# A change to a kernel

A Trainium2 kernel in Tile. Each change is traced through the code before it is run; then its result is given, and at the end why.

## The inputs

From the reference program:

~~~python
D_MODEL = 2048
BATCH = 1
SEQ = 256
DEPTH = 2
HEAD_DIM = 128
CHUNK = 128
QB = 128
N_A_GROUPS = 8
A_WIDTH = N_A_GROUPS * HEAD_DIM
N_B_HEADS = 8
DILATED_CONFIGS = ((128, 1), (512, 4), (2048, 16))
N_B_GROUPS = len(DILATED_CONFIGS)
B_WIDTH = N_B_HEADS * HEAD_DIM
MIX_WIDTH = A_WIDTH + B_WIDTH
IN_WIDTH = 2 * A_WIDTH + N_B_GROUPS * B_WIDTH + 2 * B_WIDTH
D_FF = -(-8 * D_MODEL // (3 * 256)) * 256
ROPE_THETA = 10000.0
EPS = 1e-6
kernel_name = "hybrid_gmlp_dilated_attn_block"
_drawn_inputs = setup_inputs
def setup_inputs(seed: int = 0) -> dict:
    key = jax.random.key(seed)
    ks = jax.random.split(key, 17)
    f32 = jnp.float32
    nrm = lambda k, shape, scale: jax.random.normal(k, shape, f32) * scale
    gain = lambda k, shape: 1.0 + 0.02 * jax.random.normal(k, shape, f32)
    return {
        "x": jax.random.normal(ks[0], (BATCH, SEQ, D_MODEL), f32),
        "mix_norm": gain(ks[1], (DEPTH, D_MODEL)),
        "w_in": nrm(ks[2], (DEPTH, D_MODEL, IN_WIDTH), D_MODEL ** -0.5),
        "a_ln_g": gain(ks[3], (DEPTH, N_A_GROUPS, HEAD_DIM)),
        "a_ln_b": nrm(ks[4], (DEPTH, N_A_GROUPS, HEAD_DIM), 0.02),
        "a_w_s": nrm(ks[5], (DEPTH, N_A_GROUPS, CHUNK, CHUNK), CHUNK ** -0.5),
        "a_b_s": gain(ks[6], (DEPTH, N_A_GROUPS, CHUNK)),
        "q_norm": gain(ks[7], (DEPTH, HEAD_DIM)),
        "k_norm": gain(ks[8], (DEPTH, HEAD_DIM)),
        "a_out_norm": gain(ks[9], (DEPTH, A_WIDTH)),
        "b_out_norm": gain(ks[10], (DEPTH, B_WIDTH)),
        "w_out": nrm(ks[11], (DEPTH, MIX_WIDTH, D_MODEL), MIX_WIDTH ** -0.5),
        "ffn_norm": gain(ks[12], (DEPTH, D_MODEL)),
        "w_gate": nrm(ks[13], (DEPTH, D_MODEL, D_FF), D_MODEL ** -0.5),
        "w_up": nrm(ks[14], (DEPTH, D_MODEL, D_FF), D_MODEL ** -0.5),
        "w_down": nrm(ks[15], (DEPTH, D_FF, D_MODEL), D_FF ** -0.5),
    }
def setup_inputs(seed=0):
    import zlib
    import numpy as np
    out = dict(_drawn_inputs(seed))
    spreads = {}
    factors = {'a_ln_g': 7.763,
     'a_ln_b': 7.719,
     'a_b_s': 4.954,
     'q_norm': 5.402,
     'k_norm': 5.722,
     'a_out_norm': 3.857,
     'b_out_norm': 3.748,
     'ffn_norm': 3.88}
    for name, (base, spread) in spreads.items():
        noise = np.random.default_rng([zlib.crc32(name.encode()), seed]).standard_normal(out[name].shape)
        drawn = base * np.exp(spread * noise) if base else spread * noise
        out[name] = __import__('jax').numpy.asarray(drawn.astype(out[name].dtype))
    for name, factor in factors.items():
        out[name] = (out[name] * factor).astype(out[name].dtype)
    return out
~~~

## The kernel

This version passes the check below. Lines that stand in the diff are not repeated here, as marked.

~~~python
from contextlib import ExitStack
import concourse.bass as bass
import concourse.tile as tile
from concourse import mybir
from concourse._compat import with_exitstack
from concourse.masks import make_identity
F32 = mybir.dt.float32
F32R = mybir.dt.float32r
BF16 = mybir.dt.bfloat16
ACTF = mybir.ActivationFunctionType
ALU = mybir.AluOpType
P = 128
D = 2048
SEQ = 256
NT = SEQ // P
DEPTH = 2
KD = D // P
NG = 8
NH = 8
HH = 4
W = 512
D_FF = 5632
NFF = D_FF // W
KFF = D_FF // P
A_WIDTH = 1024
DIL = ((128, 1), (512, 4), (2048, 16))
NQ = len(DIL)
EPS = 1e-6
BIG = 1e30
KC = 2
RAW_BUFS = 5
W_BUFS = 4
# ... lines 33 to 38 stand in the diff
        self.kts = kts
        self.operand = operand
        self.done = done
@with_exitstack
# ... lines 43 to 48 stand in the diff
    w_p = ctx.enter_context(tc.tile_pool(name="w_p", bufs=W_BUFS))
    tmp = ctx.enter_context(tc.tile_pool(name="tmp", bufs=5))
    st_p = ctx.enter_context(tc.tile_pool(name="st_p", bufs=32))
    mm_p = ctx.enter_context(tc.tile_pool(name="mm_p", bufs=4, space=PSUM))
    sc_p = ctx.enter_context(tc.tile_pool(name="sc_p", bufs=1, space=PSUM))
    sd_p = ctx.enter_context(tc.tile_pool(name="sd_p", bufs=2, space=PSUM))
    def slot(shape, dtype, name):
        return gen.tile(shape, dtype, tag="g", name=name)
    def t2(name, shape=(P, W), dtype=F32):
        return tmp.tile(list(shape), dtype, tag="t2", name=name)
    def stat(name, shape):
        return st_p.tile(list(shape), F32, tag="st", name=name)
    def side(name, shape=(P, 2, SEQ)):
        return sd_p.tile(list(shape), F32, tag="sd", name=name)
    ident = const.tile([P, P], F32, name="ident")
    mhalf = const.tile([P, 16], F32, name="mhalf")
    junk = const.tile([P, W], BF16, name="junk")
    masks = const.tile([P, NQ, P + SEQ], BF16, name="masks")
    cs = const.tile([P, 2, NT, P], F32, name="cs")
    mixg = const.tile([P, DEPTH, KD], F32, name="mixg")
    ffng = const.tile([P, DEPTH, KD], F32, name="ffng")
    aog = const.tile([P, DEPTH, NG], F32, name="aog")
    bog = const.tile([P, DEPTH, NH], F32, name="bog")
# ... lines 72 to 123 stand in the diff
    layers = [Layer() for _ in range(DEPTH)]
    for l, L in enumerate(layers):
        L.l = l
        L.xT = {}
        L.fT = {}
        L.aT = {}
# ... lines 130 to 136 stand in the diff
            hi, lo = table[kt // 4]
            sl = slice(t * P, (t + 1) * P)
            return hi[:, kt % 4, sl], lo[:, kt % 4, sl]
        return get
# ... lines 141 to 246 stand in the diff
                lambda t: b_out[:, t, :], lambda hi, lo: L.bT.__setitem__(half, (hi, lo)),
                lambda k: bog[:, L.l, half * HH + k:half * HH + k + 1], "bT")
        return job
    def attn_unit(L, half, h, t, left):
# ... lines 251 to 350 stand in the diff
                lambda k: aog[:, L.l, blk * HH + k:blk * HH + k + 1], "aT")
            if blk == 1:
                L.r_a = row_scale(L.ass, 2, 1024, f"ra{L.l}")
        return job
# ... lines 355 to 363 stand in the diff
        if j == D // W - 1:
# ... lines 365 to 377 stand in the diff
                yield from x_columns(
                    j, L.fss, L.fT, lambda k: ffng[:, L.l, k:k + 1], scale_done)
# ... lines 380 to 415 stand in the diff
            yield from x_columns(j, N.xss, N.xT, lambda k: mixg[:, N.l, k:k + 1], scale_done)
        return job
    blocks = []
    for l, L in enumerate(layers):
        L.xss = const.tile([P, NT, 4], F32, name=f"xss{l}")
        L.fss = const.tile([P, NT, 4], F32, name=f"fss{l}")
        L.ass = const.tile([P, NT, 2], F32, name=f"ass{l}")
        L.bss = const.tile([P, NT, 2], F32, name=f"bss{l}")
        kd = list(range(KD))
        order = []
        for half in range(2):
            order.append((10 + half, qk_done(L, half, "k")))
            for g in range(NQ):
                order.append((4 + 2 * g + half, qk_done(L, half, g)))
            order.append((12 + half, v_done(L, half)))
        for blk in range(2):
            order.append((2 + blk, gv_done(L, blk)))
            order.append((blk, gu_done(L, blk)))
        for j, done in order:
            blocks.append(Block(aps["w_in"][l, j], kd, operand(L.xT), done))
        blocks[-len(order)].first = L
        for j, part in ((0, "b"), (1, "b"), (0, "a"), (1, "a"), (2, "b"), (2, "a"), (3, "b"), (3, "a")):
            kts = list(range(8)) if part == "a" else list(range(8, 16))
            tab = operand(L.aT if part == "a" else L.bT)
            blocks.append(Block(
                aps["w_out"][l, j], kts, (lambda kt, t, tab=tab: tab(kt % 8, t)), wout_done(L, j, part)))
        for j in range(NFF):
            blocks.append(Block(aps["w_gate"][l, j], kd, operand(L.fT), gate_done(L, j)))
            blocks.append(Block(aps["w_up"][l, j], kd, operand(L.fT), up_done(L, j)))
        for j in range(D // W):
            blocks.append(Block(aps["w_down"][l, j], list(range(KFF)), operand(L.hT), down_done(L, j)))
    chunks = []
    for b in blocks:
        for i in range(0, len(b.kts), KC):
            chunks.append((b, b.kts[i]))
    raw_t = {}
    split_t = {}
    n_dma = [0]
    n_split = [0]
    def dma_to(i):
        while n_dma[0] <= min(i, len(chunks) - 1):
            b, kt = chunks[n_dma[0]]
            r = raw_p.tile([P, KC, W], F32, tag="raw", name="raw")
            nc.sync.dma_start(out=r, in_=b.src[kt // KC])
            raw_t[n_dma[0]] = r
            n_dma[0] += 1
    def split_to(i):
        while n_split[0] <= min(i, len(chunks) - 1):
            n = n_split[0]
            dma_to(n)
# ... lines 466 to 473 stand in the diff
        nc.sync.dma_start(out=mixg, in_=aps["mix_norm"])
        stage = []
        for j in range(4):
            a = slot([P, 4, SEQ], F32, "xstage")
            nc.sync.dma_start(out=a, in_=aps["xT"][j])
            stage.append(a)
            dma_to(j)
        for j in range(4):
            hi = slot([P, 4, SEQ], F32R, "xTh")
            lo = slot([P, 4, SEQ], F32R, "xTl")
            for k in range(4):
                split_scaled(
# ... lines 486 to 513 stand in the diff
            first = getattr(b, "first", None)
            if first is not None:
                add(layer_consts(first))
            Z = [mm_p.tile([P, W], F32, tag="mm", name=f"Z{t}") for t in range(NT)]
            for n, kt in enumerate(b.kts):
                if n % KC == 0:
                    split_to(c + SPLIT_AHEAD)
                    dma_to(c + DMA_AHEAD)
                    wh, wl = split_t.pop(c)
                    c += 1
                k = n % KC
                for t in range(NT):
                    hi, lo = b.operand(kt, t)
                    nc.tensor.matmul(out=Z[t], lhsT=hi, rhs=wh[:, k, :], start=n == 0, stop=False)
# ... lines 528 to 539 stand in the diff
    a = a.reshape(l, k // (P * KC), KC, P, n // W, W)
    return np.ascontiguousarray(a.transpose(0, 4, 1, 3, 2, 5))
def _constants():
    import ml_dtypes
    import numpy as np
    f = np.float32
    pos = np.arange(SEQ, dtype=f)
    inv = f(1.0) / (f(10000.0) ** (np.arange(0, P, 2, dtype=f) / f(P)))
    ang = (pos[:, None] * inv[None, :]).astype(f)
    cos, sin = np.cos(ang).astype(f), np.sin(ang).astype(f)
    cs = np.stack([np.concatenate([cos, cos], 1), np.concatenate([-sin, sin], 1)])
    cs = np.ascontiguousarray(cs.reshape(2, NT, P, P).transpose(2, 0, 1, 3))
    d = np.arange(SEQ)[:, None] - np.arange(SEQ)[None, :]
    m = np.stack([(d >= 0) & (d % r == 0) & (d <= w) for w, r in DIL], 1)
    m = np.where(m, f(0), f(BIG))
    m = np.concatenate([m[:P, :, :P], m[P:, :, :]], 2)
    return cs, m.astype(ml_dtypes.bfloat16)
def kernel(**inputs):
    import numpy as np
    import concourse.bacc as bacc
    from concourse.bass_utils import run_bass_kernel_spmd
    a = {k: np.asarray(v) for k, v in inputs.items()}
    x = a["x"].reshape(SEQ, D)
    def per_row(g):
        return np.ascontiguousarray(g.reshape(DEPTH, -1, P).transpose(2, 0, 1))
    def with_swap(g):
        h = P // 2
        return np.ascontiguousarray(
            np.stack([g, np.concatenate([g[:, h:], g[:, :h]], 1)], 1)).reshape(DEPTH, 2 * P)
    cs, masks = _constants()
    arrays = {
        "x": np.ascontiguousarray(x),
        "xT": np.ascontiguousarray(x.T.reshape(4, 4, P, SEQ).transpose(0, 2, 1, 3)),
        "mix_norm": per_row(a["mix_norm"]),
        "ffn_norm": per_row(a["ffn_norm"]),
        "a_out_norm": per_row(a["a_out_norm"]),
        "b_out_norm": per_row(a["b_out_norm"]),
        "a_b_s": per_row(a["a_b_s"]),
        "a_ln_g": a["a_ln_g"].reshape(DEPTH, A_WIDTH),
        "a_ln_b": a["a_ln_b"].reshape(DEPTH, A_WIDTH),
        "a_w_s": np.ascontiguousarray(a["a_w_s"].transpose(0, 3, 1, 2)),
        "q_norm": with_swap(a["q_norm"]),
        "k_norm": with_swap(a["k_norm"]),
        "w_in": _lay_w(a["w_in"]),
        "w_out": _lay_w(a["w_out"]),
        "w_gate": _lay_w(a["w_gate"]),
        "w_up": _lay_w(a["w_up"]),
        "w_down": _lay_w(a["w_down"]),
        "cs": cs,
        "masks": masks,
    }
    nc = bacc.Bacc("TRN2", target_bir_lowering=False, num_devices=1)
    aps, feed = {}, {}
    for name, arr in arrays.items():
        feed[f"in_{name}"] = arr
        aps[name] = nc.dram_tensor(
            f"in_{name}", arr.shape, mybir.dt.from_np(arr.dtype), kind="ExternalInput").ap()
    aps["out"] = nc.dram_tensor("out_0", (SEQ, D), F32, kind="ExternalOutput").ap()
    with tile.TileContext(nc) as tc:
        trunk_kernel(tc, aps)
    res = run_bass_kernel_spmd(nc, [feed], core_ids=[0])
    return res.results[0]["out_0"].reshape(1, SEQ, D)
~~~

## The check

Each version is built for the chip and then run in the instruction-level simulator with its race detector on. The run must end, and the outputs must be finite and agree with the reference within bounds. A version can fail by a data race, a semaphore race, a deadlock, NaN or inf, wrong values, a read of memory that it has not written, or a refusal by the build. The simulator fills memory that was never written with NaN and refuses most reads of bytes that still belong to an earlier tile. Tile gives a tile its slot at its first write; tiles of one tag take their slots in the order in which the code first writes them, while other ready work may be reordered; a deadlock over slots is found when the kernel is built.

## Change 1, to the kernel above

~~~diff
--- before.py
+++ after.py
@@ -33,6 +33,56 @@
 SPLIT_AHEAD = 3
 DMA_AHEAD = SPLIT_AHEAD + RAW_BUFS - 1
 GEN_BUFS = 30
+MM_NS = 214
+MARGIN_NS = 250
+BACKLOG_NS = 2500
+UNITS = 3
+class Queues:
+    def __init__(self):
+        self.pe = 0.0
+        self.at = {"act": 0.0, "dve": 0.0, "pool": 0.0}
+        self.chain = 0.0
+    def spend(self, engine, ns):
+        start = max(self.at[engine], self.chain, self.pe)
+        self.at[engine] = start + ns
+        self.chain = start + ns + 90
+    def spend_pe(self, ns):
+        self.pe = max(self.pe, self.chain) + ns
+        self.chain = self.pe + 90
+    def backlog(self):
+        return max(self.at["act"], self.at["dve"]) - self.pe
+class Engine:
+    def __init__(self, queues, engine, name, cost):
+        self._q, self._e, self._name, self._cost = queues, engine, name, cost
+    def __getattr__(self, op):
+        f = getattr(self._e, op)
+        def call(**kw):
+            n = 1
+            for d in kw["out"].shape[1:]:
+                n *= d
+            self._q.spend(self._name, self._cost(op, n, kw))
+            return f(**kw)
+        return call
+def act_cost(op, n, kw):
+    return 90 + 0.84 * n + (0 if isinstance(kw.get("scale", 1.0), float) else 90)
+def dve_cost(op, n, kw):
+    if op == "bn_stats":
+        n = 128
+    return 70 + n * (0.52 if op == "tensor_scalar" else 1.05)
+def pool_cost(op, n, kw):
+    return 1000
+class Lease:
+    def __init__(self, q, n):
+        self.q, self.free = q, [0.0] * n
+    def can(self, n):
+        return sum(f <= self.q.pe for f in self.free) >= n
+    def take(self, n=1):
+        if not self.can(n):
+            yield lambda: self.can(n)
+        self.free.sort()
+        del self.free[:n]
+    def give(self, n=1):
+        self.free += [self.q.chain] * n
 class Block:
     def __init__(self, src, kts, operand, done):
         self.src = src
@@ -43,6 +93,14 @@
 def trunk_kernel(ctx: ExitStack, tc: tile.TileContext, aps: dict):
     nc = tc.nc
     PSUM = bass.MemoryType.PSUM
+    q = Queues()
+    act = Engine(q, nc.scalar, "act", act_cost)
+    dve = Engine(q, nc.vector, "dve", dve_cost)
+    pool = Engine(q, nc.gpsimd, "pool", pool_cost)
+    t2_lease = Lease(q, 5)
+    sd_lease = Lease(q, 2)
+    sc_lease = Lease(q, 1)
+    unit_lease = Lease(q, UNITS)
     const = ctx.enter_context(tc.tile_pool(name="const", bufs=1))
     gen = ctx.enter_context(tc.tile_pool(name="gen", bufs=GEN_BUFS))
     raw_p = ctx.enter_context(tc.tile_pool(name="raw_p", bufs=RAW_BUFS))
@@ -72,52 +130,78 @@
     bs = const.tile([P, DEPTH, NG], F32, name="bs")
     xs = [const.tile([P, D], F32, name=f"xs{t}") for t in range(NT)]
     def rsqrt(out, in_, scale, n):
-        s = stat("rsq", [P, n])
-        nc.vector.tensor_scalar(out=s, in0=in_, scalar1=scale, scalar2=EPS, op0=ALU.mult, op1=ALU.add)
-        nc.gpsimd.tensor_tensor(out=out, in0=s, in1=mhalf[:, :n], op=ALU.pow)
+        flat = 1
+        for d in n:
+            flat *= d
+        s = stat("rsq", [P, *n])
+        e = mhalf[:, :flat]
+        if len(n) == 2:
+            e = e.rearrange("p (a b) -> p a b", a=n[0])
+        dve.tensor_scalar(out=s, in0=in_, scalar1=scale, scalar2=EPS, op0=ALU.mult, op1=ALU.add)
+        pool.tensor_tensor(out=out, in0=s, in1=e, op=ALU.pow)
+    def pause(ns):
+        q.chain = max(q.chain, q.pe) + ns
+        yield
+    class Job:
+        def __init__(self, steps):
+            self.steps = steps
+            self.t = q.pe
+            self.when = None
+        def step(self):
+            saved, q.chain = q.chain, self.t
+            try:
+                self.when = next(self.steps)
+            except StopIteration:
+                jobs.remove(self)
+            self.t, q.chain = q.chain, saved
     jobs = []
-    now = [0]
-    def add(gen_):
-        jobs.append([now[0] + 1, gen_])
-    def run_jobs():
+    def add(steps):
+        jobs.append(Job(steps))
+    def run_jobs(limit=BACKLOG_NS):
         for job in list(jobs):
-            if job[0] <= now[0]:
-                try:
-                    job[0] = now[0] + (next(job[1]) or 1)
-                except StopIteration:
-                    jobs.remove(job)
+            if job.t + MARGIN_NS <= q.pe and (job.when is None or job.when()):
+                if q.backlog() <= limit:
+                    job.step()
     def drain(ready):
+        stuck = 0
         while not ready():
-            assert jobs, "operand is never made"
-            now[0] += 1
-            run_jobs()
+            assert stuck < 2000, "operand is never made"
+            stuck += 1
+            q.pe += 100
+            run_jobs(1e9)
     def split_scaled(hi, lo, src, g):
-        nc.scalar.activation(out=hi, in_=src, func=ACTF.Copy, scale=g)
-        nc.vector.scalar_tensor_tensor(
+        act.activation(out=hi, in_=src, func=ACTF.Copy, scale=g)
+        dve.scalar_tensor_tensor(
             out=lo, in0=src, scalar=g, in1=hi.bitcast(F32), op0=ALU.mult, op1=ALU.subtract)
     def transpose_pair(src_of, c0, name):
         tp = side(name)
         for i in range(2):
             for t in range(NT):
+                q.spend_pe(108)
                 nc.tensor.transpose(
                     out=tp[:, i, t * P:(t + 1) * P], in_=src_of(t)[:, (c0 + i) * P:(c0 + i + 1) * P],
                     identity=ident)
         return tp
-    def quad_T(src_of, put, g_of, name, delay=2):
+    def quad_T(src_of, put, g_of, name):
+        yield from sd_lease.take(2)
         hi = slot([P, 4, SEQ], F32R, name + "h")
         lo = slot([P, 4, SEQ], F32R, name + "l")
+        tps = [transpose_pair(src_of, 2 * pr, name + "p") for pr in range(2)]
+        yield
         for pr in range(2):
-            tp = transpose_pair(src_of, 2 * pr, name + "p")
-            yield 1
+            tp = tps[pr]
             if g_of is None:
                 sl = slice(2 * pr, 2 * pr + 2)
-                nc.scalar.activation(out=hi[:, sl, :], in_=tp, func=ACTF.Copy)
-                nc.vector.tensor_tensor(
+                act.activation(out=hi[:, sl, :], in_=tp, func=ACTF.Copy)
+                dve.tensor_tensor(
                     out=lo[:, sl, :], in0=tp, in1=hi[:, sl, :].bitcast(F32), op=ALU.subtract)
             else:
                 for i in range(2):
                     k = 2 * pr + i
                     split_scaled(hi[:, k, :], lo[:, k, :], tp[:, i, :], g_of(k))
+            sd_lease.give()
+            if pr == 0:
+                yield
         put(hi, lo)
     class Layer:
         pass
@@ -130,7 +214,8 @@
         L.bT = {}
         L.hT = {}
         L.kv = {}
-        L.attn_done = 0
+        L.s = {}
+        L.tab_ready = False
     def operand(table):
         def get(kt, t):
             drain(lambda: kt // 4 in table)
@@ -141,106 +226,117 @@
     def row_scale(ssq, n, width, name):
         r = const.tile([P, NT], F32, name=name)
         s = stat("rs", [P, NT])
-        nc.vector.tensor_reduce(out=s, in_=ssq, axis=mybir.AxisListType.X, op=ALU.add)
-        rsqrt(r, s, 1.0 / width, NT)
+        dve.tensor_reduce(out=s, in_=ssq, axis=mybir.AxisListType.X, op=ALU.add)
+        rsqrt(r, s, 1.0 / width, (NT,))
         return r
     def layer_consts(L):
         l = L.l
-        yield 7
+        yield from pause(9000)
+        yield from t2_lease.take(2)
         L.tab = slot([P, 4, NT, P], F32, "tab")
-        for i, nm in enumerate(("q_norm", "k_norm")):
-            g = t2("gn", (P, 2, P))
-            nc.sync.dma_start(out=g, in_=aps[nm][l].partition_broadcast(P))
-            yield 2
+        g = [t2("gn", (P, 2, P)) for _ in range(2)]
+        for i, nm in enumerate(("k_norm", "q_norm")):
+            nc.sync.dma_start(out=g[i], in_=aps[nm][l].partition_broadcast(P))
+        yield from pause(6000)
+        for i in range(2):
             for j in range(2):
                 for t in range(NT):
-                    nc.vector.scalar_tensor_tensor(
+                    dve.scalar_tensor_tensor(
                         out=L.tab[:, 2 * i + j, t, :], in0=cs[:, j, t, :],
-                        scalar=-(P ** -0.5) if i == 0 else 1.0, in1=g[:, j, :],
+                        scalar=1.0 if i == 0 else -(P ** -0.5), in1=g[i][:, j, :],
                         op0=ALU.mult, op1=ALU.mult)
-            yield 1
+            t2_lease.give()
+            yield
         L.tab_ready = True
-        yield 2
+        yield from pause(9000)
         L.lng = slot([P, A_WIDTH], F32, "lng")
         L.lnb = slot([P, A_WIDTH], F32, "lnb")
         L.wsT = slot([P, NG, P], F32, "wsT")
         nc.sync.dma_start(out=L.lng, in_=aps["a_ln_g"][l].partition_broadcast(P))
         nc.sync.dma_start(out=L.lnb, in_=aps["a_ln_b"][l].partition_broadcast(P))
         nc.sync.dma_start(out=L.wsT, in_=aps["a_w_s"][l])
-        yield 4
-        nc.gpsimd.affine_select(
+        yield from pause(9000)
+        pool.affine_select(
             out=L.wsT, in_=L.wsT, pattern=[[0, NG], [1, P]], compare_op=ALU.is_ge, fill=0.0,
             base=0, channel_multiplier=-1)
     def qk_done(L, half, which):
         def job(Z):
-            i = 0 if which != "k" else 1
+            i = 0 if which == "k" else 1
+            yield lambda: hasattr(L, "r")
+            ssq = stat("qss", [P, NT, HH])
+            for t in range(NT):
+                for h in range(HH):
+                    act.activation(
+                        out=junk[:, :P], in_=Z[t][:, h * P:(h + 1) * P], func=ACTF.Square,
+                        scale=L.r[:, t:t + 1], accum_out=ssq[:, t, h:h + 1])
+                yield
+            f = stat("qf", [P, NT, HH])
+            rsqrt(f, ssq, 1.0 / P, (NT, HH))
+            yield lambda: L.tab_ready
+            yield from t2_lease.take(4)
+            f2 = stat("qf2", [P, NT, HH])
+            for t in range(NT):
+                dve.tensor_scalar(
+                    out=f2[:, t, :], in0=f[:, t, :], scalar1=L.r[:, t:t + 1], scalar2=None,
+                    op0=ALU.mult)
             ro = []
-            fs = []
-            for t in range(NT):
-                ssq = stat("qss", [P, HH])
-                for h in range(HH):
-                    nc.scalar.activation(
-                        out=junk[:, :P], in_=Z[t][:, h * P:(h + 1) * P], func=ACTF.Square,
-                        scale=L.r[:, t:t + 1], accum_out=ssq[:, h:h + 1])
-                f = stat("qf", [P, HH])
-                rsqrt(f, ssq, 1.0 / P, HH)
-                fs.append(f)
-                yield 1
-            yield 1
-            for t in range(NT):
-                f2 = stat("qf2", [P, HH])
-                nc.vector.tensor_scalar(
-                    out=f2, in0=fs[t], scalar1=L.r[:, t:t + 1], scalar2=None, op0=ALU.mult)
+            pns = []
+            for t in range(NT):
                 pn = t2("pn", (P, HH, P))
-                nc.vector.tensor_tensor(
+                dve.tensor_tensor(
                     out=pn, in0=Z[t].rearrange("p (h d) -> p h d", h=HH),
-                    in1=f2.unsqueeze(2).to_broadcast([P, HH, P]), op=ALU.mult)
+                    in1=f2[:, t, :].unsqueeze(2).to_broadcast([P, HH, P]), op=ALU.mult)
+                pns.append(pn)
+                yield
+            for t in range(NT):
+                pn = pns[t]
                 o = t2("ro", (P, HH, P))
-                yield 1
                 A = L.tab[:, 2 * i, t, :]
                 B = L.tab[:, 2 * i + 1, t, :]
                 hf = P // 2
                 for a, b in ((0, hf), (hf, 0)):
-                    nc.vector.tensor_tensor(
+                    dve.tensor_tensor(
                         out=o[:, :, a:a + hf], in0=pn[:, :, b:b + hf],
                         in1=B[:, a:a + hf].unsqueeze(1).to_broadcast([P, HH, hf]), op=ALU.mult)
-                yield 1
-                nc.vector.tensor_tensor(
+                yield
+                dve.tensor_tensor(
                     out=pn, in0=pn, in1=A.unsqueeze(1).to_broadcast([P, HH, P]), op=ALU.mult)
-                nc.vector.tensor_tensor(out=o, in0=o, in1=pn, op=ALU.add)
+                dve.tensor_tensor(out=o, in0=o, in1=pn, op=ALU.add)
+                t2_lease.give()
                 ro.append(o.rearrange("p h d -> p (h d)"))
-                yield 1
-            yield 2
+                yield
+            yield from sd_lease.take(2)
             dst = slot([P, HH, SEQ], F32, f"{which}T")
+            tps = [transpose_pair(lambda t: ro[t], 2 * pr, "qkp") for pr in range(2)]
+            t2_lease.give(2)
+            yield
             for pr in range(2):
-                tp = transpose_pair(lambda t: ro[t], 2 * pr, "qkp")
-                yield 1
-                nc.scalar.activation(out=dst[:, 2 * pr:2 * pr + 2, :], in_=tp, func=ACTF.Copy)
+                act.activation(out=dst[:, 2 * pr:2 * pr + 2, :], in_=tps[pr], func=ACTF.Copy)
+                sd_lease.give()
             L.kv[half, which] = dst
         return job
     def v_done(L, half):
         def job(Z):
             v = slot([P, NT, W], F32, "v")
             for t in range(NT):
-                nc.scalar.activation(out=v[:, t, :], in_=Z[t], func=ACTF.Copy, scale=L.r[:, t:t + 1])
+                act.activation(out=v[:, t, :], in_=Z[t], func=ACTF.Copy, scale=L.r[:, t:t + 1])
             L.kv[half, "v"] = v
             b_out = slot([P, NT, W], F32, "b_out")
             L.kv[half, "b"] = b_out
-            yield 2
-            while not all((half, w) in L.kv for w in ("k", 0, 1, 2)):
-                yield 1
+            yield lambda: all((half, w) in L.kv for w in ("k", 0, 1, 2))
             units = [(h, t) for h in range(HH) for t in range(NT)]
             left = [len(units)]
             for h, t in units:
+                yield from unit_lease.take()
+                yield from sc_lease.take()
                 add(attn_unit(L, half, h, t, left))
-                yield 3
-            while left[0]:
-                yield 1
-            yield 3
-            for t in range(NT):
-                nc.scalar.activation(
+                yield
+            yield lambda: not left[0]
+            for t in range(NT):
+                act.activation(
                     out=junk, in_=b_out[:, t, :], func=ACTF.Square,
                     accum_out=L.bss[:, t, half:half + 1])
+            yield
             if half == 1:
                 L.r_b = row_scale(L.bss, 2, 1024, f"rb{L.l}")
             yield from quad_T(
@@ -251,100 +347,117 @@
         n = (t + 1) * P
         kT = L.kv[half, "k"]
         v = L.kv[half, "v"]
+        s = slot([P, NQ + 1, n], F32, "s")
+        p = slot([P, NQ + 1, n], F32, "p")
+        ps = s[:, NQ, :]
+        pT = p[:, NQ, :].rearrange("p (c k) -> p c k", k=P)
         sc = sc_p.tile([P, NQ, SEQ], F32, tag="sc", name="sc")
         for g in range(NQ):
+            q.spend_pe(1.67 * n)
             nc.tensor.matmul(
                 out=sc[:, g, :n], lhsT=L.kv[half, g][:, h, t * P:(t + 1) * P], rhs=kT[:, h, :n],
                 start=True, stop=True)
-        yield 1
-        s = slot([P, NQ, n], F32, "s")
+        yield
         m = stat("m", [P, 1])
         moff = 0 if t == 0 else P
-        nc.vector.tensor_tensor_reduce(
-            out=s, in0=sc[:, :, :n], in1=masks[:, :, moff:moff + n], scale=1.0, scalar=3.0e38,
-            op0=ALU.add, op1=ALU.min, accum_out=m)
-        p = slot([P, NQ, n], F32, "p")
+        dve.tensor_tensor_reduce(
+            out=s[:, :NQ, :], in0=sc[:, :, :n], in1=masks[:, :, moff:moff + n], scale=1.0,
+            scalar=3.0e38, op0=ALU.add, op1=ALU.min, accum_out=m)
+        sc_lease.give()
         lsum = stat("l", [P, 1])
-        nc.scalar.activation(out=p, in_=s, func=ACTF.Exp, scale=-1.0, bias=m, accum_out=lsum)
-        yield 1
-        ps = t2("ps", (P, n))
-        nc.vector.tensor_tensor(out=ps, in0=p[:, 0, :], in1=p[:, 1, :], op=ALU.add)
-        nc.vector.tensor_tensor(out=ps, in0=ps, in1=p[:, 2, :], op=ALU.add)
+        act.activation(
+            out=p[:, :NQ, :], in_=s[:, :NQ, :], func=ACTF.Exp, scale=-1.0, bias=m, accum_out=lsum)
+        yield
+        dve.tensor_tensor(out=ps, in0=p[:, 0, :], in1=p[:, 1, :], op=ALU.add)
+        dve.tensor_tensor(out=ps, in0=ps, in1=p[:, 2, :], op=ALU.add)
         rl = stat("rl", [P, 1])
-        nc.vector.reciprocal(out=rl, in_=lsum)
-        yield 3
+        dve.reciprocal(out=rl, in_=lsum)
+        yield
+        yield from sd_lease.take()
         tp = side("pT", (P, t + 1, P))
         for c in range(t + 1):
+            q.spend_pe(108)
             nc.tensor.transpose(out=tp[:, c, :], in_=ps[:, c * P:(c + 1) * P], identity=ident)
-        yield 1
-        pT = t2("pTs", (P, t + 1, P))
-        nc.scalar.activation(out=pT, in_=tp, func=ACTF.Copy)
-        yield 2
+        yield
+        act.activation(out=pT, in_=tp, func=ACTF.Copy)
+        sd_lease.give()
+        yield
+        yield from sd_lease.take()
         o = side("o", (P, P))
         for c in range(t + 1):
+            q.spend_pe(214)
             nc.tensor.matmul(
                 out=o, lhsT=pT[:, c, :], rhs=v[:, c, h * P:(h + 1) * P], start=c == 0, stop=c == t)
-        yield 1
-        nc.scalar.activation(
+        yield
+        act.activation(
             out=L.kv[half, "b"][:, t, h * P:(h + 1) * P], in_=o, func=ACTF.Copy, scale=rl)
+        sd_lease.give()
+        unit_lease.give()
         left[0] -= 1
     def gv_done(L, blk):
         def job(Z):
+            yield from t2_lease.take(2)
             vh = slot([P, NT, HH, P], F32, "vh")
             vg = []
             for t in range(NT):
                 a = t2("vg")
-                nc.scalar.activation(out=a, in_=Z[t], func=ACTF.Gelu, scale=L.r[:, t:t + 1])
+                act.activation(out=a, in_=Z[t], func=ACTF.Gelu, scale=L.r[:, t:t + 1])
                 vg.append(a)
-            yield 1
-            for t in range(NT):
-                mv = stat("mv", [P, HH, 2])
+            yield
+            mv = stat("mv", [P, NT, HH, 2])
+            for t in range(NT):
                 for g in range(HH):
                     bst = stat("bst", [P, 6])
-                    nc.vector.bn_stats(out=bst, in_=vg[t][:, g * P:(g + 1) * P])
-                    nc.vector.bn_aggr(out=mv[:, g, :], in_=bst)
-                rstd = stat("rstd", [P, HH])
-                rsqrt(rstd, mv[:, :, 1], 1.0, HH)
-                yield 1
+                    dve.bn_stats(out=bst, in_=vg[t][:, g * P:(g + 1) * P])
+                    dve.bn_aggr(out=mv[:, t, g, :], in_=bst)
+                yield
+            rstd = stat("rstd", [P, NT, HH])
+            rsqrt(rstd, mv[:, :, :, 1], 1.0, (NT, HH))
+            yield
+            for t in range(NT):
                 for g in range(HH):
-                    nc.vector.tensor_scalar(
+                    dve.tensor_scalar(
                         out=vh[:, t, g, :], in0=vg[t][:, g * P:(g + 1) * P],
-                        scalar1=mv[:, g, 0:1], scalar2=rstd[:, g:g + 1],
+                        scalar1=mv[:, t, g, 0:1], scalar2=rstd[:, t, g:g + 1],
                         op0=ALU.subtract, op1=ALU.mult)
+                t2_lease.give()
+                yield
                 flat = vh[:, t, :, :].rearrange("p h d -> p (h d)")
                 sl = slice(blk * W, (blk + 1) * W)
-                nc.vector.tensor_tensor(out=flat, in0=flat, in1=L.lng[:, sl], op=ALU.mult)
-                nc.vector.tensor_tensor(out=flat, in0=flat, in1=L.lnb[:, sl], op=ALU.add)
-                yield 1
+                dve.tensor_tensor(out=flat, in0=flat, in1=L.lng[:, sl], op=ALU.mult)
+                dve.tensor_tensor(out=flat, in0=flat, in1=L.lnb[:, sl], op=ALU.add)
+                yield
             L.kv["vh", blk] = vh
         return job
     def gu_done(L, blk):
         def job(Z):
             ug = slot([P, NT, HH, P], F32, "ug")
-            ao = slot([P, NT, HH, P], F32, "ao")
-            vh = L.kv["vh", blk]
-            for t in range(NT):
-                nc.scalar.activation(
+            for t in range(NT):
+                act.activation(
                     out=ug[:, t, :, :].rearrange("p h d -> p (h d)"), in_=Z[t], func=ACTF.Gelu,
                     scale=L.r[:, t:t + 1])
-            for pr in range(2):
-                gt = side("gt", (P, 2, NT, P))
-                for i in range(2):
-                    g = 2 * pr + i
-                    nc.tensor.matmul(
-                        out=gt[:, i, :, :], lhsT=L.wsT[:, blk * HH + g, :], rhs=vh[:, :, g, :],
-                        start=True, stop=True)
-                yield 1
-                for i in range(2):
-                    g = 2 * pr + i
-                    nc.vector.scalar_tensor_tensor(
-                        out=ao[:, :, g, :], in0=gt[:, i, :, :],
-                        scalar=bs[:, L.l, blk * HH + g:blk * HH + g + 1], in1=ug[:, :, g, :],
-                        op0=ALU.add, op1=ALU.mult)
-            yield 1
+            yield lambda: ("vh", blk) in L.kv
+            vh = L.kv["vh", blk]
+            yield from sd_lease.take(2)
+            ao = slot([P, NT, HH, P], F32, "ao")
+            gts = [side("gt", (P, 2, NT, P)) for pr in range(2)]
+            for g in range(HH):
+                q.spend_pe(427)
+                nc.tensor.matmul(
+                    out=gts[g // 2][:, g % 2, :, :], lhsT=L.wsT[:, blk * HH + g, :],
+                    rhs=vh[:, :, g, :], start=True, stop=True)
+            yield
+            for g in range(HH):
+                dve.scalar_tensor_tensor(
+                    out=ao[:, :, g, :], in0=gts[g // 2][:, g % 2, :, :],
+                    scalar=bs[:, L.l, blk * HH + g:blk * HH + g + 1], in1=ug[:, :, g, :],
+                    op0=ALU.add, op1=ALU.mult)
+                if g % 2:
+                    sd_lease.give()
+            yield
             rows = [ao[:, t, :, :].rearrange("p h d -> p (h d)") for t in range(NT)]
             for t in range(NT):
-                nc.scalar.activation(
+                act.activation(
                     out=junk, in_=rows[t], func=ACTF.Square, accum_out=L.ass[:, t, blk:blk + 1])
             yield from quad_T(
                 lambda t: rows[t], lambda hi, lo: L.aT.__setitem__(blk, (hi, lo)),
@@ -355,9 +468,8 @@
     def x_columns(j, ssq, table, g_of, scale_done):
         cols = slice(j * W, (j + 1) * W)
         for t in range(NT):
-            nc.scalar.activation(
+            act.activation(
                 out=junk, in_=xs[t][:, cols], func=ACTF.Square, accum_out=ssq[:, t, j:j + 1])
-        yield 1
         yield from quad_T(
             lambda t: xs[t][:, cols], lambda hi, lo: table.__setitem__(j, (hi, lo)),
             lambda k: g_of(4 * j + k), "xT")
@@ -365,13 +477,14 @@
             scale_done()
     def wout_done(L, j, part):
         def job(Z):
+            yield lambda: hasattr(L, "r_" + part)
             cols = slice(j * W, (j + 1) * W)
             r = L.r_a if part == "a" else L.r_b
             for t in range(NT):
-                nc.vector.scalar_tensor_tensor(
+                dve.scalar_tensor_tensor(
                     out=xs[t][:, cols], in0=Z[t], scalar=r[:, t:t + 1], in1=xs[t][:, cols],
                     op0=ALU.mult, op1=ALU.add)
-            yield 1
+            yield
             if part == "a":
                 def scale_done():
                     L.r2 = row_scale(L.fss, 4, D, f"r2{L.l}")
@@ -380,36 +493,36 @@
         return job
     def gate_done(L, j):
         def job(Z):
-            L.s = []
-            for t in range(NT):
-                s = t2("s")
-                nc.scalar.activation(out=s, in_=Z[t], func=ACTF.Silu, scale=L.r2[:, t:t + 1])
-                L.s.append(s)
-            return
-            yield
+            yield lambda: hasattr(L, "r2")
+            yield from t2_lease.take(2)
+            s = [t2("s") for t in range(NT)]
+            for t in range(NT):
+                act.activation(out=s[t], in_=Z[t], func=ACTF.Silu, scale=L.r2[:, t:t + 1])
+            L.s[j] = s
         return job
     def up_done(L, j):
         def job(Z):
-            s = L.s
-            for t in range(NT):
-                nc.vector.scalar_tensor_tensor(
+            s = L.s.pop(j)
+            for t in range(NT):
+                dve.scalar_tensor_tensor(
                     out=s[t], in0=Z[t], scalar=L.r2[:, t:t + 1], in1=s[t],
                     op0=ALU.mult, op1=ALU.mult)
-            yield 2
+            yield
             yield from quad_T(
                 lambda t: s[t], lambda hi, lo: L.hT.__setitem__(j, (hi, lo)), None, "hT")
+            t2_lease.give(2)
         return job
     def down_done(L, j):
         def job(Z):
             cols = slice(j * W, (j + 1) * W)
             for t in range(NT):
-                nc.vector.tensor_tensor(
+                dve.tensor_tensor(
                     out=xs[t][:, cols], in0=Z[t], in1=xs[t][:, cols], op=ALU.add)
                 if L.l == DEPTH - 1:
                     nc.sync.dma_start(out=aps["out"][t * P:(t + 1) * P, cols], in_=xs[t][:, cols])
             if L.l == DEPTH - 1:
                 return
-            yield 1
+            yield
             N = layers[L.l + 1]
             def scale_done():
                 N.r = row_scale(N.xss, 4, D, f"r1{N.l}")
@@ -466,8 +579,10 @@
             r = raw_t.pop(n)
             wh = w_p.tile([P, KC, W], F32R, tag="wh", name="wh")
             wl = w_p.tile([P, KC, W], F32R, tag="wl", name="wl")
-            nc.scalar.activation(out=wh, in_=r, func=ACTF.Copy)
-            nc.vector.tensor_tensor(out=wl, in0=r, in1=wh.bitcast(F32), op=ALU.subtract)
+            saved, q.chain = q.chain, q.pe
+            act.activation(out=wh, in_=r, func=ACTF.Copy)
+            dve.tensor_tensor(out=wl, in0=r, in1=wh.bitcast(F32), op=ALU.subtract)
+            q.chain = saved
             split_t[n] = (wh, wl)
             n_split[0] += 1
     def first_xT(L):
@@ -486,28 +601,29 @@
                     hi[:, k, :], lo[:, k, :], stage[j][:, k, :], mixg[:, 0, 4 * j + k:4 * j + k + 1])
             L.xT[j] = (hi, lo)
             split_to(j)
-            yield 1
     def first_r(L):
-        yield 6
+        yield from pause(12000)
         for t in range(NT):
             nc.sync.dma_start(out=xs[t], in_=aps["x"][t * P:(t + 1) * P, :])
-        for dst, nm in ((cs, "cs"), (ffng, "ffn_norm"), (aog, "a_out_norm"), (bog, "b_out_norm"),
+            yield from pause(5000)
+        nc.sync.dma_start(out=cs, in_=aps["cs"])
+        for t in range(NT):
+            for j in range(4):
+                act.activation(
+                    out=junk, in_=xs[t][:, j * W:(j + 1) * W], func=ACTF.Square,
+                    accum_out=L.xss[:, t, j:j + 1])
+            yield
+        L.r = row_scale(L.xss, 4, D, "r10")
+        yield from pause(12000)
+        for dst, nm in ((ffng, "ffn_norm"), (aog, "a_out_norm"), (bog, "b_out_norm"),
                         (bs, "a_b_s"), (masks, "masks")):
             nc.sync.dma_start(out=dst, in_=aps[nm])
-        yield 6
-        for t in range(NT):
-            for j in range(4):
-                nc.scalar.activation(
-                    out=junk, in_=xs[t][:, j * W:(j + 1) * W], func=ACTF.Square,
-                    accum_out=L.xss[:, t, j:j + 1])
-            yield 1
-        L.r = row_scale(L.xss, 4, D, "r10")
     with tc.manual_schedule():
         make_identity(nc, ident)
         nc.vector.memset(mhalf, -0.5)
-        add(first_xT(layers[0]))
-        now[0] += 1
-        run_jobs()
+        first_xT(layers[0])
+        q.pe = max(q.at.values())
+        q.chain = q.pe
         add(first_r(layers[0]))
         c = 0
         for b in blocks:
@@ -528,12 +644,10 @@
                     nc.tensor.matmul(out=Z[t], lhsT=hi, rhs=wl[:, k, :], start=False, stop=False)
                     nc.tensor.matmul(
                         out=Z[t], lhsT=lo, rhs=wh[:, k, :], start=False, stop=n == len(b.kts) - 1)
-                now[0] += 1
+                q.pe += 3 * NT * MM_NS
                 run_jobs()
             add(b.done(Z))
-        while jobs:
-            now[0] += 1
-            run_jobs()
+        drain(lambda: not jobs)
 def _lay_w(a):
     import numpy as np
     l, k, n = a.shape
~~~

### Trace

1. The diff, in order.
 - Constants, `Queues`, `Engine`, `Lease`: a clock kept while the kernel is being written. They emit nothing themselves except by forwarding `f(**kw)`.
 - `trunk_kernel` head: wrappers `act`, `dve`, `pool`, and leases of 5 (t2), 2 (sd), 1 (sc) and 3 units.
 - `rsqrt`, `pause`, `Job`, `run_jobs`, `drain`: jobs now run by model time, with up to 8 exponents of `mhalf`.
 - `quad_T`: both side tiles are filled first, under an sd lease.
 - `layer_consts`: both `gn` loads precede both table builds, and `cs` is read between pauses.
 - `qk_done`, `v_done`, `attn_unit`: conditions and leases; `ps` and `pT` move into row `NQ` of `s` and `p`.
 - `gv_done`, `gu_done`, `x_columns`, `wout_done`, `gate_done`, `up_done`, `down_done`: the same operations with new yields.
 - `split_to`: the clock's chain is saved and restored.
 - `first_xT` becomes a plain function. `first_r` loads `xs`, then `cs`, then the gains and masks.
 - Main loop: `q.pe += 3 * NT * MM_NS` for each k tile.

2. Sizes of the widened tiles. `s` and `p` are [P, 4, n], at most 4 x 256 x 4 = 4096 bytes, the same as `slot([P, 4, SEQ], F32, ...)`. The gen slot does not grow. `ps` for n = 256 lies in row 3, and `pT` takes row 3 of `p` as [P, t+1, 128]. The Exp writes only rows 0 to 2 of `p`, so row 3 is not overwritten by it. Row 3 of `s` is first written by the `ps` add before the transposes read it. These close.

3. `rsqrt` with (NT, HH): flat = 8 and `mhalf` has 16 columns, set by `nc.vector.memset(mhalf, -0.5)` before any job. The GpSimd operands `s`, `e` and `out` are all in SBUF; the Trainium skill bars GpSimd only from PSUM. Closed.

4. Model time in block 0. Take pe = 0 at `q.pe = max(q.at.values())`. Each k tile adds 3 x 2 x 214 = 1284. Block 0 is the `k` block with 16 k tiles, ending at 20544. Its operands are in `L.xT`, filled for j = 0..3 by `first_xT`, so `drain` adds nothing.

5. Can the backlog test hold jobs back here? A split made at the start of a chunk costs act 90 + 0.84 x 1024 = 950, then 90, then dve 70 + 1.05 x 1024 = 1145. DVE ends about 2185 after that pe, and `run_jobs` comes 1284 later, so the backlog is about 900, below 2500. Chunks 0 to 3 were split in `first_xT`, before pe was set to the maximum. Nothing is delayed.

6. `first_r`, added at pe 0 before the loop.
 - k tile 1, pe 1284: `yield from pause(12000)` sets its time to 13284.
 - It needs pe >= 13534: k tile 11, pe 14124. It loads `xs[0]`, and `pause(5000)` gives 19124.
 - It needs 19374: k tile 16, pe 20544. It loads `xs[1]`, and the pause gives 25544.
 - It needs 25794: k tile 21, pe 26964 (block 1). Here `nc.sync.dma_start(out=cs, in_=aps["cs"])` is emitted.

7. `layer_consts(first)`, added as block 0 begins, also at pe 0.
 - k tile 1, pe 1284: `pause(9000)` gives 10284.
 - It needs 10534: k tile 9, pe 11556. `t2_lease.take(2)` finds five entries of 0.0 and does not yield. The two `gn` loads are emitted, and `pause(6000)` gives 17556.
 - It needs 17806: k tile 14, pe 17976. The job has no `when` condition, so it steps and emits `dve.scalar_tensor_tensor(... in0=cs[:, j, t, :], ...)` for both j and both t.

8. Does anything write `cs` before k tile 14? `make_identity` writes `ident`, the memset writes `mhalf`, and `first_xT` loads `mixg`. The only write of `cs` is the DMA in `first_r`. It was formerly emitted after one `yield 6`, ahead of the table build, which came after 7 and 2 ticks. Now it sits behind pauses of 12000, 5000 and 5000, while the reader waits only 9000 and 6000. The second table half (`q_norm`, one further step on) also runs well before k tile 21.

9. Could ordering by Tile mend this? Dependencies follow the written accesses: the read is written first, so the later DMA becomes a write after a read and is ordered behind it. The read itself has no producer. It therefore takes bytes of `cs` that no instruction has written, on every schedule. `cs` is a const tile with a single allocation, and no earlier tile could supply those values. This is a finding.

10. Other places, briefly. The `qk_done` job of block 0 waits for `L.r`, set near k tile 27, and its `pn` reads of Z come about k tile 33, after block 2's first matmuls into the reused mm slots have been written. Is that a cycle? PE would wait for DVE; the DVE work before `pn` consists of splits whose w_p slots belong to earlier matmuls, so a cycle does not follow from these lines. How the builder treats that order cannot be read here, and it comes later than step 7. `masks` and `bs` are loaded after `first_r`'s final pause of 12000, near k tile 37, while attention starts only after block 4. Those are written in time. `ffng`, `aog` and `bog` follow in the same step, before their readers.

11. Weighing. The certain fault, and the earliest in the stream, is the `cs` read at k tile 14 against its load at k tile 21. The Z reuse is only a possible second fault. The forecast is a refused or NaN-filled read of never-written memory; the read itself is the first failure, with any NaN in q and k a consequence of it.

Verdict before the run: it reads memory that it has not written, or goes out of bounds (chance of passing: 4 in 100).

### Result

The version deadlocked.

~~~text
DeadlockException: Deadlock detected!
Tile wh_556 (needed by I-558, InstActivation from kernel.py::64) is waiting for a slot of tag 'wh' (without tag= or offset=, a tile's tag is its name) of pool 'w_p' (bufs=4); all of that tag's slots are held by wh_452, wh_481, wh_503, wh_527.
Tile raw_584 (needed by I-585, InstDMACopy from kernel.py::572) is waiting for a slot of tag 'raw' (without tag= or offset=, a tile's tag is its name) of pool 'raw_p' (bufs=5); all of that tag's slots are held by raw_456, raw_485, raw_507, raw_531, raw_560.
Tile Z1_526 (needed by I-536, InstMatmult from kernel.py::643) is waiting for a slot of tag 'mm' of pool 'mm_p' (bufs=4); all of that tag's slots are held by Z0_345, Z0_525, Z1_183, Z1_346.
If the tiles on a line above must be live at the same time, raise bufs= for their tag or give some of them another tag.
  line 712, in kernel: with tile.TileContext(nc) as tc:
~~~

## Trying a fix

Step 10 met this Z reuse but denied the cycle. By the names' order Z1_183 is block 0's, Z0_345 and Z1_346 block 1's, Z0_525 and Z1_526 block 2's. By the model clock, `qk_done` of block 0 emits `pn` for t=0 at k tile 34 and for t=1 at 35, because `first_r` sets `L.r` only at 27. Tile 35 first emits the split of wh_556. Its four slots feed block 2's matmuls, queued behind I-536, which awaits Z1_183's last read: the DVE `pn` behind that split. raw_584 follows. A repair can emit every Z read before the slot is written again; any `done` job may be late, so a lease at the allocation covers all eight. Steps 7 and 8 also hold: `cs` must load before the table.

~~~diff
--- before.py
+++ after.py
@@ -102,4 +102,5 @@
     sc_lease = Lease(q, 1)
     unit_lease = Lease(q, UNITS)
+    mm_lease = Lease(q, 4)
     const = ctx.enter_context(tc.tile_pool(name="const", bufs=1))
     gen = ctx.enter_context(tc.tile_pool(name="gen", bufs=GEN_BUFS))
@@ -288,4 +289,5 @@
                     in1=f2[:, t, :].unsqueeze(2).to_broadcast([P, HH, P]), op=ALU.mult)
                 pns.append(pn)
+                mm_lease.give()
                 yield
             for t in range(NT):
@@ -321,4 +323,5 @@
             for t in range(NT):
                 act.activation(out=v[:, t, :], in_=Z[t], func=ACTF.Copy, scale=L.r[:, t:t + 1])
+            mm_lease.give(NT)
             L.kv[half, "v"] = v
             b_out = slot([P, NT, W], F32, "b_out")
@@ -404,4 +407,5 @@
                 act.activation(out=a, in_=Z[t], func=ACTF.Gelu, scale=L.r[:, t:t + 1])
                 vg.append(a)
+                mm_lease.give()
             yield
             mv = stat("mv", [P, NT, HH, 2])
@@ -437,4 +441,5 @@
                     out=ug[:, t, :, :].rearrange("p h d -> p (h d)"), in_=Z[t], func=ACTF.Gelu,
                     scale=L.r[:, t:t + 1])
+            mm_lease.give(NT)
             yield lambda: ("vh", blk) in L.kv
             vh = L.kv["vh", blk]
@@ -485,4 +490,5 @@
                     out=xs[t][:, cols], in0=Z[t], scalar=r[:, t:t + 1], in1=xs[t][:, cols],
                     op0=ALU.mult, op1=ALU.add)
+            mm_lease.give(NT)
             yield
             if part == "a":
@@ -499,4 +505,5 @@
             for t in range(NT):
                 act.activation(out=s[t], in_=Z[t], func=ACTF.Silu, scale=L.r2[:, t:t + 1])
+            mm_lease.give(NT)
             L.s[j] = s
         return job
@@ -508,4 +515,5 @@
                     out=s[t], in0=Z[t], scalar=L.r2[:, t:t + 1], in1=s[t],
                     op0=ALU.mult, op1=ALU.mult)
+            mm_lease.give(NT)
             yield
             yield from quad_T(
@@ -521,4 +529,5 @@
                 if L.l == DEPTH - 1:
                     nc.sync.dma_start(out=aps["out"][t * P:(t + 1) * P, cols], in_=xs[t][:, cols])
+            mm_lease.give(NT)
             if L.l == DEPTH - 1:
                 return
@@ -604,8 +613,8 @@
     def first_r(L):
         yield from pause(12000)
+        nc.sync.dma_start(out=cs, in_=aps["cs"])
         for t in range(NT):
             nc.sync.dma_start(out=xs[t], in_=aps["x"][t * P:(t + 1) * P, :])
             yield from pause(5000)
-        nc.sync.dma_start(out=cs, in_=aps["cs"])
         for t in range(NT):
             for j in range(4):
@@ -631,4 +640,6 @@
             if first is not None:
                 add(layer_consts(first))
+            drain(lambda: mm_lease.can(NT))
+            list(mm_lease.take(NT))
             Z = [mm_p.tile([P, W], F32, tag="mm", name=f"Z{t}") for t in range(NT)]
             for n, kt in enumerate(b.kts):
~~~

With four leased `mm` slots, a block's first matmul is emitted only after the last reads of the Z tiles it replaces, so this cycle cannot form. `drain` lets the waiting jobs finish, since none of their Z reads needs a later block. `cs` now loads at k tile 11, before the table at 14. No tile is added. The main risk is the `gen` pool: its 30 slots have no lease, and the shifted job order could expose an overrun that this deadlock hid. Chance of passing: 70 in 100.

The patched version passed the check.

The pass confirms that the deadlock is gone; the patched version was not run on a chip. The lease cures the fault. It asks for more than the rule needs: `can(NT)` holds back Z0 until both slots count as free by the model clock. The `cs` move was never tested alone. On "queued behind I-536": I-536 itself also reads wh_452.

## Why change 1 failed

The deciding rule comes from the code and the message: under `tc.manual_schedule()` each engine runs its instructions in the order written, and a slot is freed only after its tile's last access, here a read. A last read written on its engine behind work that needs the blocked matmuls can therefore never run.

Before the change fixed ticks protected these lines: `L.r` was set at k tile 15 and `pn` of t=1 came at k tile 23, well ahead of block 2.

On a chip. The build stops while the instructions are being ordered, so no program exists and nothing reaches a chip.

The trace in hindsight. Step 10 went wrong: "the DVE work before `pn` consists of splits whose w_p slots belong to earlier matmuls, so a cycle does not follow". It assumed that every split ahead of `pn` could get a slot; with `SPLIT_AHEAD = 3` and `W_BUFS = 4`, counting which chunk each split reuses would have shown otherwise. Its k tile 33 for `pn` is too early: with the pool's 1000 ns in `rsqrt` counted, the reads come at 34 and 35. Its k tile 37 for `masks` and `bs` is early too: the pause starts from the job's own time, about 37910, so the loads come at k tile 40, still ahead of their readers.

Steps 8 and 9 on `cs` find a likely real second fault that no run showed: the load was emitted after the read. The patched version moves that load ahead of the table build, so it lacks the fault. Step 11 was false in ranking it first, since the build stops before any read happens. Step 1 is wrong in a small way about "the same operations with new yields": `x_columns` loses a yield, `gv_done` merges two `rsqrt` calls into one, and `gv_done`, `gu_done` and `gate_done` also take leases.

To carry over. When a change lets the last read of a pooled tile be emitted later, check that it still comes before the instruction that reuses the slot, or at least that neither it nor anything ahead of it on its own engine waits, directly or through others, for that instruction or for work queued behind it.
